# A change to a kernel

A Trainium2 kernel in raw Bass. Each change is traced through the code before it is run; then its result is given, and at the end why.

## The inputs

From the reference program:

~~~python
D_MODEL = 1024
BATCH = 1
SEQ = 256
DEPTH = 1
DEC_BATCH = 8
DEC_SEQ = 4
PAST_LEN = 2048
PAGE_SIZE = 128
HG_HEADS = 4
HG_DK = 128
HG_DV = 128
HG_WIDTH_K = HG_HEADS * HG_DK
HG_WIDTH_V = HG_HEADS * HG_DV
HG_CHUNK = 64
AT_HEADS = 8
AT_DH = 64
AT_WIDTH = AT_HEADS * AT_DH
MOBA_BLOCK = 256
MOBA_TOPK = 3
Q_BLOCK = 128
ROPE_THETA = 10000.0
D_FF = -(-8 * D_MODEL // (3 * 256)) * 256
EPS = 1e-6
IN_SIZES = (HG_WIDTH_K, HG_WIDTH_K, HG_WIDTH_V, HG_WIDTH_V, AT_WIDTH, AT_WIDTH, AT_WIDTH, D_MODEL, D_MODEL)
IN_COLS = sum(IN_SIZES)
kernel_name = "hybrid_hgrn2_moba_decoder_step"
_drawn_inputs = setup_inputs
def setup_inputs(seed: int = 0) -> dict:
    key = jax.random.key(seed)
    ks = jax.random.split(key, 24)
    f32 = jnp.float32
    n_pages = PAST_LEN // PAGE_SIZE
    n_pool = (5 * DEC_BATCH * n_pages + 3) // 4
    def nrm(k, shape, scale):
        return jax.random.normal(k, shape, f32) * scale
    def gain(k, shape):
        return 1.0 + 0.02 * jax.random.normal(k, shape, f32)
    page_table = jax.random.permutation(ks[7], n_pool)[:DEC_BATCH * n_pages].reshape(DEC_BATCH, n_pages).astype(jnp.int32)
    return {
        "x_prompt": nrm(ks[0], (BATCH, SEQ, D_MODEL), 1.0),
        "x_sample": nrm(ks[1], (DEC_BATCH, DEC_SEQ, D_MODEL), 1.0),
        "c_prompt": nrm(ks[2], (BATCH, D_MODEL), 1.0),
        "c_sample": nrm(ks[3], (DEC_BATCH, D_MODEL), 1.0),
        "state_hgrn": nrm(ks[4], (DEPTH, DEC_BATCH, HG_HEADS, HG_DK, HG_DV), 0.5),
        "cache_k": nrm(ks[5], (DEPTH, n_pool, PAGE_SIZE, AT_HEADS, AT_DH), 1.0),
        "cache_v": nrm(ks[6], (DEPTH, n_pool, PAGE_SIZE, AT_HEADS, AT_DH), 1.0),
        "page_table": page_table,
        "hg_lb": nrm(ks[8], (DEPTH + 1, HG_WIDTH_K), 1.0),
        "w_ada": nrm(ks[9], (DEPTH, D_MODEL, 6 * D_MODEL), 0.5 * D_MODEL ** -0.5),
        "b_ada": nrm(ks[10], (DEPTH, 6 * D_MODEL), 0.01),
        "g_pre1": gain(ks[11], (DEPTH, D_MODEL)),
        "g_post1": gain(ks[12], (DEPTH, D_MODEL)),
        "w_in": nrm(ks[13], (DEPTH, D_MODEL, IN_COLS), D_MODEL ** -0.5),
        "g_onorm": gain(ks[14], (DEPTH, HG_DV)),
        "w_proj_a": nrm(ks[15], (DEPTH, HG_WIDTH_V, D_MODEL), HG_WIDTH_V ** -0.5),
        "w_proj_b": nrm(ks[16], (DEPTH, AT_WIDTH, D_MODEL), AT_WIDTH ** -0.5),
        "w_out": nrm(ks[17], (DEPTH, D_MODEL, D_MODEL), D_MODEL ** -0.5),
        "g_pre2": gain(ks[18], (DEPTH, D_MODEL)),
        "g_post2": gain(ks[19], (DEPTH, D_MODEL)),
        "w_gu": nrm(ks[20], (DEPTH, D_MODEL, 2 * D_FF), D_MODEL ** -0.5),
        "w_down": nrm(ks[21], (DEPTH, D_FF, D_MODEL), D_FF ** -0.5),
    }
def setup_inputs(seed=0):
    import zlib
    import numpy as np
    out = dict(_drawn_inputs(seed))
    spreads = {}
    factors = {'g_pre1': 2.971, 'g_post1': 8.0, 'g_onorm': 8.0, 'g_pre2': 22.618, 'g_post2': 31.822}
    for name, (base, spread) in spreads.items():
        noise = np.random.default_rng([zlib.crc32(name.encode()), seed]).standard_normal(out[name].shape)
        drawn = base * np.exp(spread * noise) if base else spread * noise
        out[name] = __import__('jax').numpy.asarray(drawn.astype(out[name].dtype))
    for name, factor in factors.items():
        out[name] = (out[name] * factor).astype(out[name].dtype)
    return out
~~~

## The kernel

This version passes the check below. Parts that the changes do not touch are left out, as marked.

~~~python
from contextlib import ExitStack
import numpy as np
import concourse.bass as bass
from concourse import mybir
F32 = mybir.dt.float32
F32R = mybir.dt.float32r
I32 = mybir.dt.int32
U8 = mybir.dt.uint8
ALU = mybir.AluOpType
ACT = mybir.ActivationFunctionType
AX = mybir.AxisListType.X
P = 128
D = 1024
DT = D // P
TP = 256
NSEQ, TS = 8, 4
TSA = NSEQ * TS
T = TP + TSA
CC = 1 + NSEQ
HH, DK = 4, 128
AH, DH = 8, 64
PAIRS = AH // 2
PAST, PAGE = 2048, 128
NPG = PAST // PAGE
# ... lines 25 to 31 left out
PT_ = INW // P
# ... lines 33 to 35 left out
BC = 512
# ... lines 37 to 41 left out
R_ADA, R_PRE1, R_POST1, R_PRE2, R_POST2, R_LB, R_ON, R_ALL = 0, 48, 56, 64, 72, 80, 88, 89
def constants():
# ... lines 44 to 46 left out
    c["foldc"] = np.zeros((P, CC))
    for i in range(2 * CC):
        c["foldc"][i, i % CC] = 1
    c["ones"] = np.ones((P, P))
# ... lines 51 to 58 left out
    pos = np.concatenate([np.arange(TP), np.tile(PAST + np.arange(TS), NSEQ)]).astype(np.float32)
# ... lines 60 to 63 left out
    start = np.ones(T)
    start[[0, P]] = 0
    start[TP::TS] = 0
# ... lines 67 to 69 left out
    for r in range(32):
        for b in range(NSEQ):
            for k in range(r % TS + 1):
                own[r, b, b * TS + k] = 0
# ... lines 74 to 76 left out
    c["ownhead"] = (p[:, None] % 32 // TS == np.arange(AH)[None, :]).astype(float)
    c["sumheads"] = ((p[:, None] // 32 == np.arange(16)[None, :] // TS) & (p[:, None] % TS == np.arange(16)[None, :] % TS)).astype(float)
    c["seq"] = (p[:, None] // TS == np.arange(NSEQ)[None, :]).astype(float)
# ... lines 80 to 89 left out
def build(nc, inp, out):
    _, at = constants()
    NCONST = max(e for _, e in at.values())
    FIRST = at["eps"][1]
    base = (nc.sbuf_base + 31) // 32 * 32
    place = {}
    def sb(name, shape, dt=F32, over=None, off=0):
        nonlocal base
        size = int(np.prod(shape[1:])) * (1 if dt == U8 else 4)
        if over is None:
            o = base
            base += (size + 31) // 32 * 32
        else:
            o = place[over][0] + off
            assert off + size <= place[over][1], (name, off + size, place[over])
        place[name] = (o, size)
        return nc.alloc_sbuf_tensor_at(name, shape, dt, offset=o)
    const = sb("const", [P, NCONST])
    def C(name, rows=P):
        a, e = at[name]
        return const[0:rows, a:e]
    lvl = sb("lvl", [P, 8, P], U8)
    cols = sb("cols", [P, R_ALL])
    modT = sb("modT", [P, 48, CC])
    gain = sb("gain", [P, DT, CC])
    cst = sb("cst", [P, DT, 2 * CC], F32R)
    cs = sb("cs", [P, DT, CC])
    lbt = sb("lbt", [P, 6, HH])
    rs = sb("rs", [P, T])
    xT = sb("xT", [P, DT, T])
# ... lines 120 to 123 left out
    pgt = sb("pgt", [1, NSEQ * NPG], I32)
# ... lines 125 to 127 left out
    sb("a_area", [P, 2, DT, T])
    sb("s_area", [P, 2, DT, T])
# ... lines 130 to 133 left out
    TB = T * 4
# ... lines 135 to 137 left out
    proj = sb("proj", [P, PT_, T], F32, "proj_area")
    xtok = sb("xtok", [P, 3, D], F32, "proj_area")
    prow = sb("prow", [P, P], F32, "proj_area", 3 * D * 4)
    crow = sb("crow", [CC, D], F32, "proj_area", 3 * D * 4 + P * 4)
    h_hi = sb("h_hi", [P, DT, T], F32R, "a_area")
    h_lo = sb("h_lo", [P, DT, T], F32R, "a_area", DT * TB)
    h32 = sb("h32", [P, DT, T], F32, "s_area")
    sq = sb("sq", [P, DT, T], F32, "s_area", DT * TB)
    arow = sb("arow", [2 * CC, BC], F32, "w_area")
    lvl_i = sb("lvl_i", [P, 8, P], I32, "w_area", BC * 4)
# ... lines 148 to 152 left out
    S = sb("S", [P, NSEQ, SW], F32, "s_area")
# ... lines 154 to 173 left out
    m_hi = sb("m_hi", [P, DT, T], F32R, "a_area")
    m_lo = sb("m_lo", [P, DT, T], F32R, "a_area", DT * TB)
    f_hi = sb("f_hi", [P, DFF // P, T], F32R, "proj_area")
    f_lo = sb("f_lo", [P, DFF // P, T], F32R, "proj_area", DFF // P * TB)
    y2 = sb("y2", [P, DT, T], F32, "w_area")
    fa = sb("fa", [P, 2, T], F32, "w_area", DT * TB)
    fu = sb("fu", [P, 2, T], F32, "w_area", DT * TB + 2 * TB)
    ytok = sb("ytok", [P, 3, D], F32, "s_area")
    assert base <= nc.sbuf_usable_end, base
    ps = nc.alloc_psum_tensor("ps", [P, 8, 512], F32)
    made = {}
    def sem(name):
        if name not in made:
            made[name] = nc.alloc_semaphore(name)
        return made[name]
    def over(ap, axis, n):
        a = ap.unsqueeze(axis)
        shape = list(a.shape)
        shape[axis] = n
        return a.broadcast_to(shape)
    ident, ones, fold = C("ident"), C("ones"), C("fold")
    pools = {k: inp[k] for k in ("cache_k", "cache_v")}
    AQK = PAIRS
    NA = 46
    SAMP = slice(TP, T)
# ... lines 199 to 205 left out
    def w_src(name, row, col, rows=BK * P, width=BC):
        return inp[name][0, bass.ds(row, rows), bass.ds(col, width)].rearrange("(k p) n -> p k n", p=P)
    def slot4(s):
        return ring[:, s, :].rearrange("p (k n) -> p k n", n=BC)
    def load_pages(queue, pool, b, j, which, landed):
        for q in which:
            pg = queue.value_load(pgt[0:1, bass.ds(b * NPG + (4 * j + q), 1)], min_val=0, max_val=pools[pool].shape[1] - 1)
# ... lines 213 to 215 left out
    with block:
        @block.sync
        def _(sp):
            sp.dma_start(crow[0:1, :], inp["c_prompt"]).then_inc(sem("c_landed"), 16)
            sp.dma_start(crow[1:CC, :], inp["c_sample"]).then_inc(sem("c_landed"), 16)
# ... lines 221 to 227 left out
            with sp.Fori(0, 7) as i:
                for j, (kind, g0, k) in enumerate([("ada", 4, 0), ("ada", 4, 1), ("in", 1, 0), ("in", 1, 1)]):
# ... lines 230 to 239 left out
            sp.wait_ge(sem("table_landed"), 16)
# ... lines 241 to 251 left out
            for g in range(4):
                sp.dma_start(S0[:, 2 * g:2 * g + 2], inp["state_hgrn"][0, 2 * g:2 * g + 2].rearrange("b h d e -> d b h e")).then_inc(sem("s0_landed"), 16)
# ... lines 254 to 278 left out
                    load_gu(i * 4 + (n + j - NSLOT - 64 + 1), (n + j) % NSLOT, i * 2 + (1 + j // 2), j % 2)
            n += 20
            for cg in range(2):
                for c in range(6):
                    rows = min(BK, DFF // P - BK * c)
                    sp.wait_ge(sem("lo_split"), 2 * (n - NSLOT - 64 + 1))
                    sp.dma_start(slot4(n % NSLOT)[:, 0:rows, :], w_src("w_down", c * BK * P, cg * BC, rows=rows * P))\
                        .then_inc(sem(f"w_landed{n % NSLOT}"), 16)
                    n += 1
            for half in range(2):
                c = slice(half * 512, half * 512 + 512)
                for tt in (0, 2, 1):
                    sp.wait_ge(sem("y_tok1" if tt == 1 else "y_tok02"), half + 1 if tt == 1 else 2 * half + 1 + tt // 2)
                    if tt < 2:
                        sp.dma_start(out["y_prompt"][0, tt * P:(tt + 1) * P, c], ytok[:, tt, c]).then_inc(sem("y_stored"), 16)
                    else:
                        sp.dma_start(out["y_sample"].rearrange("b t d -> (b t) d")[:, c], ytok[0:TSA, 2, c]).then_inc(sem("y_stored"), 16)
# ... lines 296 to 305 stand in the diff
            pool.wait_ge(sem("lvl_ready"), 1)
            pool.wait_ge(sem("mod_rows_turned"), 12)
            pool.memset(Wq[:, :, :], 0.0).then_inc(sem("wq_zero"), 1)
            pool.wait_ge(sem("wq_zero"), 1)
            pool.wait_ge(sem("v_tok"), 1)
            pool.dma_start(out["v_prompt"][0, 0].rearrange("(t p) h d -> p t (h d)", p=P), vtok[:, 0:2, :]).then_inc(sem("v_stored"), 16)
            pool.dma_start(out["v_sample"][0].rearrange("b t h d -> (b t) (h d)"), vtok[0:TSA, 2, :]).then_inc(sem("v_stored"), 16)
            def queries(b, levels=0):
                if b >= 2:
                    pool.wait_ge(sem("kt_used"), 4 * (b - 1))
                for a in range(4):
                    rows = slice(32 * a, 32 * a + 32)
                    step = 2 * P + TS
                    dst = Wq[rows, b % 2, a * 32:a * 32 + AH * step].rearrange("p (h x) -> p h x", x=step)[:, :, 0:2 * P]
                    if a == 0 and b >= 2:
                        pool.wait_ge(sem("lv_diff"), min(levels + 2, 7))
                        if levels:
                            pool.wait_ge(sem("lv_ready"), levels)
                    ins = pool.tensor_copy(dst.rearrange("p h (c y) -> p h c y", y=P)[:, :, :, 0:TS],
                                           Qrep[rows].rearrange("p a s t -> p (a s) t").rearrange("p (h c) t -> p h c t", c=2)[:, :, :, b * TS:(b + 1) * TS])
# ... lines 326 to 337 left out
            def scale_level(li):
# ... lines 339 to 341 left out
                for half, src in ((1, proj[:, HQ:HQ + 4, :]), (0, proj[:, HF:HF + 4, :])):
                    sv = src[:, :, 0:r].rearrange("p h (n k) -> p h n k", k=2 * m)[:, :, :, half * m:half * m + m]
                    xv = x[:, :, 0:r].rearrange("p h (n k) -> p h n k", k=2 * m)[:, :, :, half * m:half * m + m]
                    ins = pool.tensor_tensor(xv, xv, sv, ALU.mult)
# ... lines 346 to 362 left out
                pool.wait_ge(sem("key_slots"), 4 * NSEQ - 3 + j)
                load_pages(pool, "cache_v", 0, j, [3], "v3_landed")
            with pool.Fori(1, NSEQ) as b:
                for j in range(4):
                    pool.wait_ge(sem("value_slots"), b * 4 + (j - 3))
                    load_pages(pool, "cache_v", b, j, [3], "v3_landed")
            pool.wait_ge(sem("v_stored"), 32)
            pool.wait_ge(sem("k_stored"), 32)
            h_lower(1)
        @block.scalar
        def _(act):
            step = [0]
            def link(ins):
                step[0] += 1
                ins.then_inc(sem("act_step"), 1)
                act.wait_ge(sem("act_step"), step[0])
# ... lines 379 to 392 stand in the diff
            def hi(w, landed, s, count, par, rows=BK):
                act.wait_ge(sem(f"{landed}{s}"), count)
                for half in range(2):
                    if not isinstance(w, int) or w >= 2:
                        act.wait_ge(sem("w_used"), w * 2 + (half - 3))
                    k = slice(half * rows // 2, (half + 1) * rows // 2)
                    act.activation(w_hi[:, par, k, :], slot4(s)[:, k, :], ACT.Copy).then_inc(sem("hi_split"), 1)
            def hi_a(n):
                hi(n, "w_landed", n % NSLOT, 16 * (n // NSLOT + 1), n % 2)
            def evac_ada(g, w):
                act.wait_ge(sem("w_used"), w * 2 + 2)
                if not isinstance(g, int) or g >= 1:
                    act.wait_ge(sem("mod_rows_turned"), g)
                act.activation(arow[:, :], ps[0:2 * CC, 4, :], ACT.Copy).then_inc(sem("ada_rows"), 1)
            def evac_in(g, w):
                for j in range(4):
# ... lines 409 to 412 left out
                    act.activation(proj[:, bass.ds(g * 4 + j, 1), :], ps[:, j:j + 1, 0:T], ACT.Copy).then_inc(sem("tile_out"), 1)
            def h_upper(time):
                for k in range(DT):
                    act.wait_ge(sem("h_ready"), time * DT + k + 1)
                    act.activation(h_hi[:, k, :], h32[:, k, :], ACT.Copy).then_inc(sem("h_hi"), 1)
            hi_a(0)
            hi_a(1)
            for k in range(0, DT, 2):
                act.wait_ge(sem("x_turned"), k + 2)
                act.activation(xT[:, k:k + 2, :], ps[:, k % 4:k % 4 + 2, 0:T], ACT.Copy).then_inc(sem("x_ready"), 1)
# ... lines 423 to 428 left out
            act.wait_ge(sem("x_sum"), 1)
            act.wait_ge(sem("const0_landed"), 16)
            act.activation(rs[:, :], ps[:, 7, 0:T], ACT.Sqrt, scale=1.0 / D, bias=C("eps")).then_inc(sem("root"), 1)
# ... lines 432 to 461 left out
            act.wait_ge(sem("table_landed"), 16)
# ... lines 463 to 469 left out
            act.activation(proj[:, HF:HF + 4, :], proj[:, HF:HF + 4, :], ACT.Sigmoid).then_inc(sem("sig_f"), 1)
# ... lines 471 to 479 left out
            act.activation(proj[:, UA:UA + 16, :], proj[:, UA:UA + 16, :], ACT.Sigmoid).then_inc(sem("sig_u"), 1)
            act.activation(proj[:, HG:HG + 4, :], proj[:, HG:HG + 4, :], ACT.Silu).then_inc(sem("silu_g"), 1)
            act.wait_ge(sem("f_ready"), 1)
            act.activation(hkt[:, :, :], proj[:, HF:HF + 4, :], ACT.Ln).then_inc(sem("logf"), 1)
# ... lines 484 to 541 left out
            link(act.activation(hb[:, :, SAMP], ps[:, 6, 0:HH * TSA].rearrange("p (h d) -> p h d", h=HH), ACT.Copy))
# ... lines 543 to 548 left out
            act.activation(hx[1][:, :, SAMP], ps[:, 6, 0:HH * TSA].rearrange("p (h d) -> p h d", h=HH), ACT.Sqrt, scale=1.0 / DK, bias=C("eps")).then_inc(sem("o_root"), 1)
# ... lines 550 to 552 left out
            def pa_pair(a):
                act.wait_ge(sem("pv_done"), 2 * a + 2)
                act.activation(proj[:, AQ + a, 0:TP], ps[:, 7, 0:TP], ACT.Copy).then_inc(sem("ob_p"), 1)
            for h in range(AH + 1):
# ... lines 557 to 560 left out
                if h == 5:
                    act.wait_ge(sem("oa_ready"), HH)
                    act.activation(oa_hi[:, :, :], proj[:, HQ:HQ + 4, :], ACT.Copy).then_inc(sem("oab_hi"), 1)
# ... lines 564 to 587 left out
            act.activation(ob_hi[:, :, :], proj[:, AQ:AQ + 4, :], ACT.Copy).then_inc(sem("oab_hi"), 1)
            def m_split(cg):
                act.wait_ge(sem("merged"), cg + 1)
                act.activation(m_hi[:, 4 * cg:4 * cg + 4, :], proj[:, UA + 4 * cg:UA + 4 * cg + 4, :], ACT.Copy).then_inc(sem("m_hi"), 1)
            def y_evac(cg):
                for j in range(4 * cg, 4 * cg + 4):
# ... lines 594 to 597 left out
                    act.activation(proj[:, j, :], ps[:, j % 4, 0:T], ACT.Copy).then_inc(sem("y1_out"), 1)
# ... lines 599 to 615 left out
            act.activation(rs[:, :], ps[:, 4, 0:T], ACT.Sqrt, scale=1.0 / D, bias=C("eps")).then_inc(sem("root"), 1)
            for k in range(DT):
                act.wait_ge(sem("x1_ready"), k + 1)
                act.activation(sq[:, k, :], xT[:, k, :], ACT.Square).then_inc(sem("x1_sq"), 1)
            act.wait_ge(sem("x1_sum"), 1)
            act.activation(rs[:, :], ps[:, 5, 0:T], ACT.Sqrt, scale=1.0 / D, bias=C("eps")).then_inc(sem("root"), 1)
# ... lines 622 to 641 left out
            def y2_evac(cg):
                for j in range(4):
# ... lines 644 to 647 left out
                    act.activation(y2[:, 4 * cg + j, :], ps[:, 4 * (1 - cg) + j, 0:T], ACT.Copy).then_inc(sem("y2_out"), 1)
# ... lines 649 to 659 left out
            act.activation(rs[:, :], ps[:, 4, 0:T], ACT.Sqrt, scale=1.0 / D, bias=C("eps")).then_inc(sem("root"), 1)
# ... lines 661 to 665 left out
        def _(dve):
            step = [0]
            def link(ins):
                step[0] += 1
                ins.then_inc(sem("dve_step"), 1)
                dve.wait_ge(sem("dve_step"), step[0])
            def lo(w, s, par, rows=BK):
                for half in range(2):
                    dve.wait_ge(sem("hi_split"), w * 2 + (half + 1))
                    k = slice(half * rows // 2, (half + 1) * rows // 2)
                    dve.tensor_tensor(w_lo[:, par, k, :], slot4(s)[:, k, :], w_hi[:, par, k, :].bitcast(F32), ALU.subtract).then_inc(sem("lo_split"), 1)
            def lo_a(n):
                lo(n, n % NSLOT, n % 2)
            def mod_add(g):
                dve.wait_ge(sem("mod_rows_turned"), g + 1)
                dve.tensor_tensor(modT[:, bass.ds(g * 4, 4), :], ps[:, 5, 0:4 * CC].rearrange("p (k c) -> p k c", c=CC),
                                  over(cols[:, bass.ds(g * 4 + R_ADA, 4)], 2, CC), ALU.add).then_inc(sem("mod_ready"), 1)
            def mark(ins):
                step[0] += 1
                ins.then_inc(sem("dve_step"), 1)
# ... lines 686 to 695 stand in the diff
                    if k + 1 < DT:
                        t.append(mark(dve.tensor_tensor(tmp[:, k + 1, 0:TP], src[:, k + 1, 0:TP], rs[:, 0:TP], ALU.mult)))
                    need(t[k])
                    if s is None:
                        ins = dve.scalar_tensor_tensor(dst[:, k, 0:TP], tmp[:, k, 0:TP], g[:, k, 0:1], dst[:, k, 0:TP], ALU.mult, ALU.add)
                    else:
                        ins = dve.tensor_scalar(dst[:, k, 0:TP], tmp[:, k, 0:TP], g[:, k, 0:1], s[:, k, 0:1], ALU.mult, ALU.add)
                    ins.then_inc(sem(done), 1)
            def part(k):
                return modT[:, 8 * k:8 * k + 8, :]
            dve.wait_ge(sem("c_hi"), 1)
            dve.tensor_tensor(cst[:, :, CC:2 * CC], cs[:, :, :], cst[:, :, 0:CC].bitcast(F32), ALU.subtract).then_inc(sem("c_lo"), 1)
            lo_a(0)
            lo_a(1)
            dve.wait_ge(sem("x_ready"), DT // 2)
            dve.tensor_tensor(sq[:, :, :], xT[:, :, :], xT[:, :, :], ALU.mult).then_inc(sem("x_sq"), 1)
            for g in range(1, 4):
# ... lines 713 to 724 stand in the diff
                lo(i * 4 + 10, 2, 0)
                lo(i * 4 + 11, 3, 1)
                lo(i * 4 + 12, 0, 0)
                lo(i * 4 + 13, 1, 1)
                mod_add(i + 4)
            lb0, lb1 = cols[:, R_LB:R_LB + 4], cols[:, R_LB + 4:R_LB + 8]
            link(dve.tensor_tensor(lbt[:, 0, :], lb0, lb1, ALU.max))
            dve.tensor_tensor(lbt[:, 1, :], lb0, lbt[:, 0, :], ALU.subtract)
            dve.tensor_tensor(lbt[:, 2, :], lb1, lbt[:, 0, :], ALU.subtract).then_inc(sem("lb_arg"), 1)
            for n in range(38, 42):
                lo_a(n)
            mod_add(11)
            lo_a(42)
            cosb, sinb = over(C("cos"), 1, 4), over(C("sin"), 1, 4)
            dve.wait_ge(sem("const1_landed"), 16)
            for j, (t0, scale) in enumerate(((AQ, DH ** -0.5), (AK, 1.0))):
                dve.wait_ge(sem("swapped"), j + 1)
                x = proj[:, t0:t0 + 4, :]
                link(dve.scalar_tensor_tensor(sq[:, 4 * j:4 * j + 4, :], ps[:, 4:8, 0:T], scale, sinb, ALU.mult, ALU.mult))
                dve.nop().then_inc(sem("swap_used"), 1)
                link(dve.scalar_tensor_tensor(x, x, scale, cosb, ALU.mult, ALU.mult))
                dve.tensor_tensor(x, x, sq[:, 4 * j:4 * j + 4, :], ALU.add).then_inc(sem("roped"), 1)
# ... lines 747 to 749 left out
            for pair in range(PAIRS):
                for hl in range(2):
                    rows = slice(64 * hl, 64 * hl + 64)
                    c = (2 * pair + hl) * TS
                    ins = dve.tensor_copy(Qbd[rows, pair, :, c:c + TS], proj[rows, AQ + pair, SAMP].rearrange("p (b t) -> p b t", t=TS))
# ... lines 755 to 757 left out
            link(dve.tensor_tensor(lbt[:, 3, :], lbt[:, 1, :], lbt[:, 2, :], ALU.add))
            link(dve.reciprocal(lbt[:, 3, :], lbt[:, 3, :]))
            link(dve.tensor_tensor(lbt[:, 4, :], lbt[:, 1, :], lbt[:, 3, :], ALU.mult))
            link(dve.tensor_scalar(lbt[:, 5, :], lbt[:, 4, :], -1.0, 1.0, ALU.mult, ALU.add))
# ... lines 762 to 766 left out
            dve.tensor_tensor(S[0:32, :, 512:SW], ps[0:32, 2, 0:256].rearrange("p (b k) -> p b k", b=NSEQ),
                              C("own", 32).rearrange("p (b k) -> p b k", b=NSEQ), ALU.add).then_inc(sem("own_out"), 1)
# ... lines 769 to 780 left out
            def block_sums(b):
                dve.wait_ge(sem("scores_out"), b + 1)
                dve.tensor_reduce(gpart[:, b * NB:(b + 1) * NB], cached[:, b], AX, ALU.add).then_inc(sem("gate_parts"), 1)
                dve.tensor_reduce(bmax[:, b * NB:(b + 1) * NB], cached[:, b], AX, ALU.max)
            def keep(gi):
# ... lines 786 to 789 left out
                mask = lvl[:, 7 if gi == 0 else li, :]
                b0 = 2 + 2 * (gi % 2)
                ins = dve.copy_predicated(hA[:, :, :, :].rearrange("p t h s -> p (t h) s"), over(mask, 1, 2 * HH),
                                          ps[:, b0:b0 + 2, :].rearrange("p t (h s) -> p (t h) s", h=HH))
                if gi == 0 or LEVELS[li] <= 2:
                    link(ins)
                    ins = dve.copy_predicated(hAs[:, :, :], over(mask[0:TSA, 0:TSA], 1, HH),
                                              ps[0:TSA, 6 + gi % 2, 0:HH * TSA].rearrange("p (h s) -> p h s", h=HH))
                ins.then_inc(sem("kept"), 1)
            kin, q = proj[:, HF:HF + 4, :], proj[:, HQ:HQ + 4, :]
# ... lines 800 to 803 left out
            for h in range(HH):
                ins = dve.tensor_scalar(proj[:, HF + h, :], proj[:, HF + h, :], lbt[:, 5, h:h + 1], lbt[:, 4, h:h + 1], ALU.mult, ALU.add)
# ... lines 806 to 809 left out
            dve.tensor_scalar(kin, kin, -1.0, 1.0, ALU.mult, ALU.add).then_inc(sem("kin_ready"), 1)
            for h in range(HH):
                ins = dve.tensor_tensor_scan(hb[:, h, :], C("carry"), hkt[:, h, :], 0.0, ALU.mult, ALU.add)
# ... lines 813 to 815 left out
            bp, bs = hb[:, :, 0:TP].rearrange("p h (n k) -> p h n k", k=P), hb[:, :, SAMP].rearrange("p h (n k) -> p h n k", k=TS)
            kp, ks = hkt[:, :, 0:TP].rearrange("p h (n k) -> p h n k", k=P), hkt[:, :, SAMP].rearrange("p h (n k) -> p h n k", k=TS)
            dve.tensor_tensor(kp, bp[:, :, :, P - 1:P].broadcast_to([P, HH, 2, P]), bp, ALU.subtract)
            dve.tensor_tensor(ks, bs[:, :, :, TS - 1:TS].broadcast_to([P, HH, NSEQ, TS]), bs, ALU.subtract).then_inc(sem("kd_ready"), 1)
# ... lines 820 to 824 left out
            link(dve.tensor_copy(stat[:, 332:332 + HH * NSEQ].rearrange("p (h b) -> p h b", h=HH),
                                 hqt[:, :, SAMP].rearrange("p h (b t) -> p h b t", t=TS)[:, :, :, TS - 1]))
            dve.tensor_tensor(hqt[:, :, :], hqt[:, :, :], q, ALU.mult).then_inc(sem("qt_ready"), 1)
# ... lines 828 to 830 left out
            dve.tensor_tensor(hkt[:, :, :], hkt[:, :, :], kin, ALU.mult).then_inc(sem("kt_ready"), 1)
# ... lines 832 to 847 left out
            g_m, g_n = over(g3, 2, NB), over(g3, 3, NB)
# ... lines 849 to 851 left out
            link(dve.tensor_tensor(cmp2[:, :, :, :], cmp2[:, :, :, :], over(C("tie").rearrange("p (n m) -> p n m", n=NB), 1, NSEQ), ALU.mult))
            link(dve.tensor_tensor(cmp1[:, :, :, :], cmp1[:, :, :, :], cmp2[:, :, :, :], ALU.add))
            link(dve.tensor_reduce(pen.rearrange(bn, b=NSEQ), cmp1[:, :, :, :], AX, ALU.add))
            link(dve.tensor_scalar(pen, pen, TOPK - 0.5, NEG, ALU.is_gt, ALU.mult))
            link(dve.tensor_tensor(bmax, bmax, pen, ALU.add))
# ... lines 857 to 862 left out
            def choose(b):
                dve.tensor_tensor(cached[:, b], cached[:, b], over(pen[:, b * NB:(b + 1) * NB], 2, 64), ALU.add).then_inc(sem("s_chosen"), 1)
# ... lines 865 to 867 left out
            dve.tensor_scalar(shift, ps[:, 1, 64:72], -1.0, None, ALU.mult).then_inc(sem("shift_ready"), 1)
# ... lines 869 to 875 left out
            def sample_values(h):
                dve.tensor_tensor(vms[:, :, :], over(hvs[:, h, :], 1, NSEQ), over(C("seq", TSA), 2, DK), ALU.mult).then_inc(sem("vm_ready"), 1)
            dve.wait_ge(sem("h_tok"), 1)
            sample_values(0)
            def sample_state(h):
# ... lines 881 to 883 left out
                eb = over(stat[:, 332 + NSEQ * h:332 + NSEQ * (h + 1)], 2, DK)
                link(dve.tensor_tensor(S0[:, :, h, :], S0[:, :, h, :], eb, ALU.mult))
                if h == 0:
                    for hh in range(HH):
                        ins = dve.scalar_tensor_tensor(Sfin[:, hh, :], D0[:, hh, :], stat[:, 328 + hh:329 + hh], ps[:, 7, hh * DK:(hh + 1) * DK], ALU.mult, ALU.add)
                    ins.then_inc(sem("state_p"), 1)
                dve.wait_ge(sem("ds_done"), h + 1)
                dve.tensor_tensor(S0[:, :, h, :], S0[:, :, h, :], ps[:, 2:4, :].rearrange("p t (b e) -> p (t b) e", e=DK), ALU.add).then_inc(sem("state_s"), 1)
# ... lines 892 to 894 left out
            link(dve.reciprocal(rden, ps[:, 1, 128:136]))
# ... lines 896 to 901 left out
            def o_normed(h):
# ... lines 903 to 905 left out
                link(dve.reciprocal(hx[1][:, h, :], hx[1][:, h, :]))
                link(dve.tensor_tensor(hb[:, h, :], hb[:, h, :], hx[1][:, h, :], ALU.mult))
                dve.scalar_tensor_tensor(proj[:, HQ + h, :], hb[:, h, :], cols[:, R_ON:R_ON + 1], proj[:, HG + h, :], ALU.mult, ALU.mult).then_inc(sem("oa_ready"), 1)
            def sample_out(g):
                dve.wait_ge(sem("v_summed"), g + 1)
                dve.scalar_tensor_tensor(om[:, :, :], ps[:, g, :].rearrange("p (h d) -> p h d", h=AH), rrow[:, g:g + 1],
                                         over(C("ownhead"), 2, DH), ALU.mult, ALU.mult).then_inc(sem("om_ready"), 1)
                dve.wait_ge(sem("ob_turned"), g + 1)
                dve.tensor_copy(proj[:, AQ:AQ + 4, TP + 16 * g:TP + 16 * g + 16], ps[:, (2, 7)[g], 0:64].rearrange("p (a t) -> p a t", a=PAIRS)).then_inc(sem("ob_s"), 1)
            def pa_mask(h):
# ... lines 916 to 919 left out
                dve.tensor_tensor(pa[:, h % 2, 0:P], ps[:, bank, 0:P], C("causal"), ALU.add)
                dve.tensor_copy(pa[:, h % 2, P:2 * P], ps[:, bank, P:2 * P])
                link(dve.tensor_tensor(pa[:, h % 2, 2 * P:3 * P], ps[:, bank, 2 * P:3 * P], C("causal"), ALU.add))
                dve.tensor_reduce(nmx[:, h % 2, 0:1], pa[:, h % 2, 0:P], AX, ALU.max, negate=True)
                dve.tensor_reduce(nmx[:, h % 2, 1:2], pa[:, h % 2, P:3 * P], AX, ALU.max, negate=True).then_inc(sem("pa_masked"), 1)
            def pa_norm(h):
                dve.wait_ge(sem("pa_exp"), h + 1)
                link(dve.reciprocal(den[:, h % 2, :], den[:, h % 2, :]))
                dve.tensor_scalar(pa[:, h % 2, 0:P], pa[:, h % 2, 0:P], den[:, h % 2, 0:1], None, ALU.mult)
                dve.tensor_scalar(pa[:, h % 2, P:3 * P], pa[:, h % 2, P:3 * P], den[:, h % 2, 1:2], None, ALU.mult).then_inc(sem("pa_ready"), 1)
            for h in range(AH):
# ... lines 931 to 936 left out
                if h == 5:
                    dve.wait_ge(sem("oab_hi"), 1)
                    dve.tensor_tensor(oa_lo[:, :, :], proj[:, HQ:HQ + 4, :], oa_hi[:, :, :].bitcast(F32), ALU.subtract).then_inc(sem("oab_lo"), 1)
# ... lines 940 to 942 left out
            def gated(cg, j):
                u = proj[:, (UA, UB)[j] + 4 * cg:(UA, UB)[j] + 4 * cg + 4, :]
                dve.wait_ge(sem("w_used"), 2 * (46 + 2 * cg + j + 1))
                dve.tensor_tensor(u, ps[:, 4 * j:4 * j + 4, 0:T], u, ALU.mult).then_inc(sem("gated"), 1)
            def merge(cg):
                ua, ub = proj[:, UA + 4 * cg:UA + 4 * cg + 4, :], proj[:, UB + 4 * cg:UB + 4 * cg + 4, :]
                dve.wait_ge(sem("gated"), 2 * cg + 2)
                dve.tensor_tensor(ua, ua, ub, ALU.add).then_inc(sem("merged"), 1)
            def m_lower(cg):
                dve.wait_ge(sem("m_hi"), cg + 1)
                dve.tensor_tensor(m_lo[:, 4 * cg:4 * cg + 4, :], proj[:, UA + 4 * cg:UA + 4 * cg + 4, :],
                                  m_hi[:, 4 * cg:4 * cg + 4, :].bitcast(F32), ALU.subtract).then_inc(sem("m_lo"), 1)
            def y1_squares(cg):
                for a, e in ((0, 4),) if cg == 0 else ((4, 5), (5, 6), (6, 7), (7, 8)):
                    dve.wait_ge(sem("y1_out"), e)
                    dve.tensor_tensor(proj[:, 8 + a:8 + e, :], proj[:, a:e, :], proj[:, a:e, :], ALU.mult).then_inc(sem("y1_sq"), 1)
# ... lines 959 to 961 left out
            dve.tensor_tensor(ob_lo[:, :, :], proj[:, AQ:AQ + 4, :], ob_hi[:, :, :].bitcast(F32), ALU.subtract).then_inc(sem("oab_lo"), 1)
            lo_b(47)
            dve.wait_ge(sem("sig_u"), 1)
            gated(0, 0)
            lo_b(48)
            gated(0, 1)
            merge(0)
            lo_b(49)
            m_lower(0)
            gated(1, 0)
            lo_b(50)
            gated(1, 1)
            merge(1)
            m_lower(1)
            lo_b(51)
            lo_b(52)
            y1_squares(0)
            lo_b(53)
# ... lines 980 to 994 stand in the diff
                dve.wait_ge(sem("f_lo"), g + 1)
                dve.tensor_tensor(fu[:, :, :], ps[:, base + 2:base + 4, 0:T], fa[:, :, :], ALU.mult).then_inc(sem("fu_ready"), 1)
            def f_lower(g):
                dve.wait_ge(sem("f_hi"), g + 1)
                dve.tensor_tensor(f_lo[:, bass.ds(g * 2, 2), :], fu[:, :, :], f_hi[:, bass.ds(g * 2, 2), :].bitcast(F32), ALU.subtract).then_inc(sem("f_lo"), 1)
            dve.nop().then_inc(sem("fu_ready"), 1)
            dve.nop().then_inc(sem("f_lo"), 1)
            with dve.Fori(0, 5) as i:
                lo(i * 4 + 56, 0, 0)
                product(i * 2, 0)
                lo(i * 4 + 57, 1, 1)
                f_lower(i * 2)
                lo(i * 4 + 58, 2, 0)
                product(i * 2 + 1, 4)
                lo(i * 4 + 59, 3, 1)
                f_lower(i * 2 + 1)
            def y2_squares(cg):
                for a, e in ((0, 4),) if cg == 0 else ((4, 5), (5, 6), (6, 7), (7, 8)):
                    dve.wait_ge(sem("y2_out"), e)
                    dve.tensor_tensor(sq[:, a:e, :], y2[:, a:e, :], y2[:, a:e, :], ALU.mult).then_inc(sem("y2_sq"), 1)
            def lo_d(i):
                lo_b(76 + i, 2 if i % 6 == 5 else BK)
            lo_d(0)
            product(10, 0)
            lo_d(1)
            f_lower(10)
            for i in range(2, 7):
                lo_d(i)
            lo_d(7)
            y2_squares(0)
            for i in range(8, 12):
# ... lines 1026 to 1034 stand in the diff
        @block.tensor
        def _(pe):
            def three(dst, lhs, x_hi, x_lo, first, last):
                h, l = lhs
                pe.matmul(dst, h, x_hi, start=first, stop=False)
                pe.matmul(dst, h, x_lo, start=False, stop=False)
                return pe.matmul(dst, l, x_hi, start=False, stop=last)
            def ada(w, par, k, g=None):
                if k == 0 and g is not None:
                    pe.wait_ge(sem("ada_rows"), g)
                for kt in range(BK):
                    if kt % 2 == 0:
                        pe.wait_ge(sem("lo_split"), w * 2 + (kt // 2 + 1))
                    c = k * BK + kt
                    pe.matmul(ps[0:2 * CC, 4, :], cst[:, c, :], w_hi[:, par, kt, :], start=c == 0, stop=False)
                    ins = pe.matmul(ps[0:2 * CC, 4, :], cst[:, c, :], w_lo[:, par, kt, :], start=False, stop=c == DT - 1)
                    if kt % 2 == 1:
                        ins.then_inc(sem("w_used"), 1)
            def turn_ada(g):
# ... lines 1054 to 1056 left out
                for j in range(4):
                    ins = pe.matmul(ps[:, 5, j * CC:(j + 1) * CC], arow[:, j * P:(j + 1) * P], C("foldc", 2 * CC), start=True, stop=True)
                ins.then_inc(sem("mod_rows_turned"), 1)
            def dense(w, par, x_hi, x_lo, kts, first, last, done, bank0=0, free=None, rows=BK):
                for half in range(2):
                    pe.wait_ge(sem("lo_split"), w * 2 + (half + 1))
                    for j in range(4):
# ... lines 1064 to 1070 left out
                        elif last and done and half == 1:
                            ins.then_inc(sem(done), 1)
            pe.wait_ge(sem("const0_landed"), 16)
            pe.wait_ge(sem("c_landed"), 32)
            for k in range(DT):
                ins = pe.transpose(ps[:, 7, k * CC:(k + 1) * CC], crow[:, k * P:(k + 1) * P], C("ident", CC)[:, 0:CC])
            ins.then_inc(sem("rows_turned"), 1)
            pe.wait_ge(sem("c_lo"), 1)
            ada(0, 0, 0)
            ada(1, 1, 1)
            pe.wait_ge(sem("x_landed"), 32)
            for k in range(DT):
                if k >= 4 and k % 2 == 0:
                    pe.wait_ge(sem("x_ready"), k // 2 - 1)
                for tt in range(3):
                    rows = P if tt < 2 else TSA
                    ins = pe.transpose(ps[:, k % 4, tt * P:tt * P + rows], xtok[0:rows, tt, k * P:(k + 1) * P], C("ident", rows)[:, 0:rows])
                ins.then_inc(sem("x_turned"), 1)
            pe.wait_ge(sem("par_landed"), 112)
            pe.transpose(ps[:, 6, 0:R_ALL], prow[0:R_ALL, :], C("ident", R_ALL)[:, 0:R_ALL]).then_inc(sem("rows_turned"), 1)
            for g in range(1, 4):
                ada(2 * g, 0, 0, g)
# ... lines 1093 to 1102 stand in the diff
            pe.wait_ge(sem("h_lo"), 8)
            dense(9, 1, h_hi, h_lo, 4, False, True, "tile_done")
            with pe.Fori(0, 7) as i:
                ada(i * 4 + 10, 0, 0, i + 4)
                ada(i * 4 + 11, 1, 1)
                dense(i * 4 + 12, 0, h_hi, h_lo, 0, True, False, "tile_done", free=("tile_out", i * 4))
                turn_ada(i + 4)
                dense(i * 4 + 13, 1, h_hi, h_lo, 4, False, True, "tile_done")
            ada(38, 0, 0, 11)
            ada(39, 1, 1)
            dense(40, 0, h_hi, h_lo, 0, True, False, "tile_done", free=("tile_out", 28))
            turn_ada(11)
            dense(41, 1, h_hi, h_lo, 4, False, True, "tile_done")
            def swap(j, t0):
                if j:
                    pe.wait_ge(sem("swap_used"), 1)
                for k in range(4):
                    ins = pe.matmul(ps[:, 4 + k, 0:T], C("swap"), proj[:, t0 + k, :], start=True, stop=True)
                ins.then_inc(sem("swapped"), 1)
            def to_tokens(t0, done):
                for tt in range(3):
                    rows = P if tt < 2 else TSA
                    for a in range(PAIRS):
                        ins = pe.transpose(ps[0:rows, 4 + tt, a * P:(a + 1) * P], proj[:, t0 + a, tt * P:tt * P + rows], ident)
                ins.then_inc(sem(done), 1)
            pe.wait_ge(sem("tile_out"), 32)
            pe.wait_ge(sem("mod_ready"), 12)
            pe.wait_ge(sem("const1_landed"), 16)
# ... lines 1131 to 1138 left out
            for i in range(4):
                ins = pe.matmul(ps[:, 7, i * P:(i + 1) * P], C(f"spread{i}"), proj[:, AQ:AQ + 4, SAMP], start=True, stop=True)
# ... lines 1141 to 1146 left out
            for b in range(NSEQ):
                for a in range(PAIRS):
                    ins = pe.matmul(ps[0:32, 2, b * TSA:(b + 1) * TSA], Qbd[:, a, b, :], proj[:, AK + a, SAMP], start=a == 0, stop=a == PAIRS - 1)
# ... lines 1150 to 1177 left out
            def turn_hgrn():
                pe.wait_ge(sem("kt_ready"), 1)
                for x, b0 in ((hkt, 2), (proj[:, HI:HI + 4, :], 4)):
# ... lines 1181 to 1186 left out
            def gram(gi):
# ... lines 1188 to 1194 left out
                left, right = (proj[:, HF:HF + 4, :], proj[:, HQ:HQ + 4, :]) if gi == 0 else (hx[li % 2], hx[li % 2])
# ... lines 1196 to 1198 left out
                if gi == 0 or LEVELS[li] <= 2:
                    for h in range(HH):
                        ins = pe.matmul(ps[0:TSA, 6 + gi % 2, h * TSA:(h + 1) * TSA], left[:, h, SAMP], right[:, h, SAMP], start=True, stop=True)
# ... lines 1202 to 1208 left out
            def hgrn_out():
                pe.wait_ge(sem("d0_ready"), 1)
                pe.wait_ge(sem("qt_ready"), 1)
                for h in range(HH):
                    for tt in range(2):
                        dst = ps[:, 4 + tt, h * P:(h + 1) * P]
                        pe.matmul(dst, hvtok[:, tt, h, :], hA[:, tt, h, :], start=True, stop=tt == 0)
                        if tt:
                            pe.matmul(dst, D0[:, h, :], hqt[:, h, P:TP], start=False, stop=True)
            def hgrn_sample_out(h):
                pe.wait_ge(sem("s0_landed"), 64)
                pe.matmul(ps[:, 6, h * TSA:(h + 1) * TSA], hvs[:, h, :], hAs[:, h, :], start=True, stop=False, skip_group_check=True)
                for b in range(NSEQ):
                    c = h * TSA + b * TS
                    ins = pe.matmul(ps[:, 6, c:c + TS], S0[:, b, h, :], hqt[:, h, TP + b * TS:TP + (b + 1) * TS], start=False, stop=b == NSEQ - 1, skip_group_check=True)
# ... lines 1224 to 1232 left out
            def o_sum():
                pe.wait_ge(sem("o_sq"), 1)
                for tt in range(3):
                    n = P if tt < 2 else TSA
                    ins = pe.matmul(ps[:, 4 + tt, 0:HH * n], ones, hx[0][:, :, tt * P:tt * P + n], start=True, stop=True)
# ... lines 1238 to 1247 left out
            def pa_scores(h):
# ... lines 1249 to 1254 left out
                qt, kt = proj[rows, AQ + h // 2, :], proj[rows, AK + h // 2, :]
# ... lines 1256 to 1313 left out
            for cg in range(2):
                for j, (x_hi, x_lo) in enumerate(((oa_hi, oa_lo), (ob_hi, ob_lo))):
# ... lines 1316 to 1325 left out
            def sum_squares(src, which, first, last, bank, done, each=None):
                for i, k in enumerate(which):
                    if each:
                        pe.wait_ge(sem(each[0]), each[1] + i + 1)
                    ins = pe.matmul(ps[:, bank, 0:T], ones, src[:, k, :], start=k == first, stop=k == last)
                if which[-1] == last:
                    ins.then_inc(sem(done), 1)
            y1sq = proj[:, 8:16, :]
# ... lines 1334 to 1337 left out
            pe.wait_ge(sem("y1_sq"), 1)
# ... lines 1339 to 1341 left out
            sum_squares(sq, range(0, 8), 0, 7, 5, "x1_sum", ("x1_sq", 0))
# ... lines 1343 to 1347 left out
            pe.wait_ge(sem("root"), 3)
# ... lines 1349 to 1355 left out
            for cg in range(2):
                for c in range(6):
# ... lines 1358 to 1365 left out
                    if cg == 1 and c == 1:
                        pe.wait_ge(sem("y2_sq"), 1)
                        sum_squares(sq, range(0, 4), 0, 7, 4, "y2_sum")
            sum_squares(sq, range(4, 8), 0, 7, 4, "y2_sum", ("y2_sq", 1))
            pe.wait_ge(sem("y2_out"), 8)
            for k in range(DT):
                pe.wait_ge(sem("x2_ready"), k + 1)
                for tt in range(3):
                    rows = P if tt < 2 else TSA
                    ins = pe.transpose(ps[0:rows, YB[tt] + k // 4, (k % 4) * P:(k % 4 + 1) * P], xT[:, k, tt * P:tt * P + rows], ident)
                if k % 4 == 3:
                    ins.then_inc(sem("y_turned"), 1)
INPUTS = ["x_prompt", "x_sample", "c_prompt", "c_sample", "state_hgrn", "cache_k", "cache_v", "page_table", "hg_lb",
          "w_ada", "b_ada", "g_pre1", "g_post1", "w_in", "g_onorm", "w_proj_a", "w_proj_b", "w_out", "g_pre2", "g_post2",
          "w_gu", "w_down"]
OUTPUTS = {
    "y_prompt": (1, TP, D), "y_sample": (NSEQ, TS, D),
    "state_p": (1, 1, HH, DK, DK), "state_s": (1, NSEQ, HH, DK, DK),
    "k_prompt": (1, 1, TP, AH, DH), "v_prompt": (1, 1, TP, AH, DH),
    "k_sample": (1, NSEQ, TS, AH, DH), "v_sample": (1, NSEQ, TS, AH, DH),
}
def kernel(**inputs):
# ... lines 1388 to 1393 left out
    arrays["const"] = constants()[0]
    arrays["lvl"] = level_masks()
    inp = {k: nc.dram_tensor(k, a.shape, mybir.dt.from_np(a.dtype), kind="ExternalInput").ap() for k, a in arrays.items()}
    out = {k: nc.dram_tensor("out_" + k, s, F32, kind="ExternalOutput").ap() for k, s in OUTPUTS.items()}
    build(nc, inp, out)
    r = run_bass_kernel_spmd(nc, [arrays], core_ids=[0]).results[0]
    return tuple(r["out_" + k] for k in OUTPUTS)
~~~

## The check

Each version is built for the chip and then run in the instruction-level simulator with its race detector on. The run must end, and the outputs must be finite and agree with the reference within bounds. A version can fail by a data race, a semaphore race, a deadlock, NaN or inf, wrong values, a read of memory that it has not written, or a refusal by the build. The simulator fills memory that was never written with NaN and refuses most reads of bytes that still belong to an earlier tile.

## Change 1, to the kernel above

~~~diff
--- before.py
+++ after.py
@@ -296,10 +296,23 @@
             sp.wait_ge(sem("y_stored"), 96)
         @block.gpsimd
         def _(pool):
+            pool.dma_start(prow[R_ADA:R_ADA + 48, :], inp["b_ada"].rearrange("o (r n) -> (o r) n", n=P)).then_inc(sem("par_landed"), 16)
+            for r, name in ((R_PRE1, "g_pre1"), (R_POST1, "g_post1"), (R_PRE2, "g_pre2"), (R_POST2, "g_post2")):
+                pool.dma_start(prow[r:r + 8, :], inp[name].rearrange("o (r n) -> (o r) n", n=P)).then_inc(sem("par_landed"), 16)
+            pool.dma_start(prow[R_LB:R_LB + 8, :], inp["hg_lb"].rearrange("o (r n) -> (o r) n", n=P)).then_inc(sem("par_landed"), 16)
+            pool.dma_start(prow[R_ON:R_ON + 1, :], inp["g_onorm"]).then_inc(sem("par_landed"), 16)
+            pool.dma_start(pgt[:, :], inp["page_table"].rearrange("(o a) b -> o (a b)", o=1)).then_inc(sem("table_landed"), 16)
+            pool.dma_start(const[:, FIRST:], inp["const"][:, FIRST:]).then_inc(sem("const1_landed"), 16)
+            pool.dma_start(lvl_i[:, :, :], inp["lvl"]).then_inc(sem("lvl_landed"), 16)
             def h_lower(time):
                 for k in range(DT):
                     pool.wait_ge(sem("h_hi"), time * DT + k + 1)
                     pool.tensor_tensor(h_lo[:, k, :], h32[:, k, :], h_hi[:, k, :].bitcast(F32), ALU.subtract).then_inc(sem("h_lo"), 1)
+            pool.wait_ge(sem("x_sq"), 1)
+            for i, n in enumerate((4, 2, 1)):
+                if i:
+                    pool.wait_ge(sem("x_folded"), i)
+                pool.tensor_tensor(sq[:, 0:n, :], sq[:, 0:n, :], sq[:, n:2 * n, :], ALU.add).then_inc(sem("x_folded"), 1)
             h_lower(0)
             pool.wait_ge(sem("lvl_landed"), 16)
             pool.tensor_copy(lvl[:, :, :], lvl_i[:, :, :]).then_inc(sem("lvl_ready"), 1)
@@ -379,14 +392,6 @@
             act.dma_start(const[:, 0:FIRST], inp["const"][:, 0:FIRST]).then_inc(sem("const0_landed"), 16)
             act.dma_start(xtok[:, 0:2, :], inp["x_prompt"][0].rearrange("(t p) d -> p t d", p=P)).then_inc(sem("x_landed"), 16)
             act.dma_start(xtok[0:TSA, 2, :], inp["x_sample"].rearrange("b t d -> (b t) d")).then_inc(sem("x_landed"), 16)
-            act.dma_start(prow[R_ADA:R_ADA + 48, :], inp["b_ada"].rearrange("o (r n) -> (o r) n", n=P)).then_inc(sem("par_landed"), 16)
-            for r, name in ((R_PRE1, "g_pre1"), (R_POST1, "g_post1"), (R_PRE2, "g_pre2"), (R_POST2, "g_post2")):
-                act.dma_start(prow[r:r + 8, :], inp[name].rearrange("o (r n) -> (o r) n", n=P)).then_inc(sem("par_landed"), 16)
-            act.dma_start(prow[R_LB:R_LB + 8, :], inp["hg_lb"].rearrange("o (r n) -> (o r) n", n=P)).then_inc(sem("par_landed"), 16)
-            act.dma_start(prow[R_ON:R_ON + 1, :], inp["g_onorm"]).then_inc(sem("par_landed"), 16)
-            act.dma_start(pgt[:, :], inp["page_table"].rearrange("(o a) b -> o (a b)", o=1)).then_inc(sem("table_landed"), 16)
-            act.dma_start(const[:, FIRST:], inp["const"][:, FIRST:]).then_inc(sem("const1_landed"), 16)
-            act.dma_start(lvl_i[:, :, :], inp["lvl"]).then_inc(sem("lvl_landed"), 16)
             act.wait_ge(sem("rows_turned"), 1)
             link(act.activation(cs[:, :, :], ps[:, 7, 0:DT * CC].rearrange("p (k c) -> p k c", c=CC), ACT.Silu))
             act.activation(cst[:, :, 0:CC], cs[:, :, :], ACT.Copy).then_inc(sem("c_hi"), 1)
@@ -686,10 +691,12 @@
                 return step[0]
             def need(n):
                 dve.wait_ge(sem("dve_step"), n)
-            def normed(dst, src, tmp, g, s, done):
+            def normed(dst, src, tmp, g, s, root, done):
                 sv = lambda x: x[:, :, SAMP].rearrange("p k (b t) -> p k b t", t=TS)
-                link(dve.tensor_tensor(tmp[:, :, SAMP], src[:, :, SAMP], over(rs[:, SAMP], 1, DT), ALU.mult))
-                link(dve.tensor_tensor(sv(tmp), sv(tmp), over(g[:, :, 1:CC], 3, TS), ALU.mult))
+                link(dve.tensor_tensor(sv(tmp), sv(src), over(g[:, :, 1:CC], 3, TS), ALU.mult))
+                dve.wait_ge(sem("root"), root)
+                link(dve.reciprocal(rs[:, :], rs[:, :]))
+                link(dve.tensor_tensor(tmp[:, :, SAMP], tmp[:, :, SAMP], over(rs[:, SAMP], 1, DT), ALU.mult))
                 at = mark(dve.tensor_tensor(sv(dst), sv(tmp), sv(dst) if s is None else over(s[:, :, 1:CC], 3, TS), ALU.add))
                 t = [mark(dve.tensor_tensor(tmp[:, 0, 0:TP], src[:, 0, 0:TP], rs[:, 0:TP], ALU.mult))]
                 for k in range(DT):
@@ -713,12 +720,10 @@
                 lo_a(2 * g)
                 lo_a(2 * g + 1)
                 mod_add(g - 1)
-            dve.wait_ge(sem("root"), 1)
-            link(dve.reciprocal(rs[:, :], rs[:, :]))
             mod_add(3)
             dve.wait_ge(sem("mod_ready"), 4)
             link(dve.scalar_tensor_tensor(gain[:, :, :], part(1), 1.0, over(cols[:, R_PRE1:R_PRE1 + DT], 2, CC), ALU.add, ALU.mult))
-            normed(h32, xT, sq, gain, part(0), "h_ready")
+            normed(h32, xT, sq, gain, part(0), 1, "h_ready")
             lo_a(8)
             lo_a(9)
             with dve.Fori(0, 7) as i:
@@ -980,15 +985,11 @@
             lo_b(54)
             y1_squares(1)
             link(dve.tensor_tensor(gain[:, :, :], part(2), over(cols[:, R_POST1:R_POST1 + DT], 2, CC), ALU.mult))
-            dve.wait_ge(sem("root"), 2)
-            link(dve.reciprocal(rs[:, :], rs[:, :]))
-            normed(xT, proj[:, 0:8, :], proj[:, 8:16, :], gain, None, "x1_ready")
+            normed(xT, proj[:, 0:8, :], proj[:, 8:16, :], gain, None, 2, "x1_ready")
             lo_b(55)
             dve.wait_ge(sem("x1_ready"), DT)
             link(dve.scalar_tensor_tensor(gain[:, :, :], part(4), 1.0, over(cols[:, R_PRE2:R_PRE2 + DT], 2, CC), ALU.add, ALU.mult))
-            dve.wait_ge(sem("root"), 3)
-            link(dve.reciprocal(rs[:, :], rs[:, :]))
-            normed(h32, xT, sq, gain, part(3), "h_ready")
+            normed(h32, xT, sq, gain, part(3), 3, "h_ready")
             def product(g, base):
                 dve.wait_ge(sem("silu_done"), g + 1)
                 dve.wait_ge(sem("w_used"), g * 4 + 112)
@@ -1026,9 +1027,7 @@
                 lo_d(i)
             y2_squares(1)
             link(dve.tensor_tensor(gain[:, :, :], part(5), over(cols[:, R_POST2:R_POST2 + DT], 2, CC), ALU.mult))
-            dve.wait_ge(sem("root"), 4)
-            link(dve.reciprocal(rs[:, :], rs[:, :]))
-            normed(xT, y2, y2, gain, None, "x2_ready")
+            normed(xT, y2, y2, gain, None, 4, "x2_ready")
             for half in range(2):
                 dve.wait_ge(sem("y_turned"), half + 1)
                 dve.tensor_copy(ytok[:, 1, half * 512:(half + 1) * 512], ps[:, YB[1] + half, :]).then_inc(sem("y_tok1"), 1)
@@ -1093,10 +1092,8 @@
                 turn_ada(g - 1)
                 ada(2 * g + 1, 1, 1)
                 if g == 1:
-                    pe.wait_ge(sem("x_sq"), 1)
-                    for k in range(DT):
-                        ins = pe.matmul(ps[:, 7, 0:T], ones, sq[:, k, :], start=k == 0, stop=k == DT - 1)
-                    ins.then_inc(sem("x_sum"), 1)
+                    pe.wait_ge(sem("x_folded"), 3)
+                    pe.matmul(ps[:, 7, 0:T], ones, sq[:, 0, :], start=True, stop=True).then_inc(sem("x_sum"), 1)
             turn_ada(3)
             pe.wait_ge(sem("h_lo"), 4)
             dense(8, 0, h_hi, h_lo, 0, True, False, "tile_done")
~~~

### Trace

1. Hunks in diff order.
   - gpsimd: gains seven `par_landed` DMAs (into `prow`), `table_landed` (`pgt`), `const1_landed` (`const[:, FIRST:]`), `lvl_landed` (`lvl_i`). It also gains three folding adds on `sq`, with `x_sq` waited and `x_folded` incremented.
   - scalar: the same DMAs leave.
   - vector `normed`: gains argument `root`. It writes `tmp` at SAMP from `src` times `g`, then waits `root`, takes the reciprocal of `rs`, then multiplies `tmp` by `rs`.
   - vector, four call sites: the `root` waits and reciprocals before the calls are removed, and `root` 1, 2, 3, 4 is passed.
   - tensor: eight `ones` matmuls over `sq` become one over `sq[:, 0, :]`, after `x_folded` 3; bank 7, `x_sum`.

2. Moved DMAs. `par_landed` gets 1 + 4 + 1 + 1 = 7 increments of 16 = 112, matching `pe.wait_ge(sem("par_landed"), 112)`. `table_landed`, `const1_landed` and `lvl_landed` keep one increment of 16 each, with waits of 16. The destinations are unchanged, and plain copies from the GpSimd queue are legal. Could pool be stuck before issuing them? They are the first instructions of its block, so no wait precedes them. This place closes.

3. Fold on pool. `x_sq` reaches 1 after DVE squares all of `sq`. Trip i=0, n=4: `sq[:, 0:4]` += `sq[:, 4:8]`, `x_folded` = 1. Trip i=1, n=2: wait 1, slots 0:2 += 2:4, count 2. Trip i=2, n=1: wait 2, slot 0 += slot 1, count 3. The result is the sum of eight squares in slot 0. Input and output partitions match per core, and each trip waits on the previous semaphore. All operands are in SBUF. One `start=True, stop=True` matmul then gives the same column sums as eight accumulated ones.

4. Is there a cycle? Pool waits for DVE's `x_sq`, which needs `x_ready`, which needs PE transposes and ACT copies that precede `ada(2, ...)`. PE waits `x_folded` 3 at g == 1. DVE's mod_adds need PE's `turn_ada`, which comes after that. Pool waits for nothing later than `x_sq`, so no cycle forms.

5. `normed` call 1: `normed(h32, xT, sq, gain, part(0), 1, "h_ready")`. The first instruction now writes `sq[:, :, SAMP]` before `root` 1. Can PE or pool still be reading `sq`? Before the call DVE runs `mod_add(3)`, which does `dve.wait_ge(sem("mod_rows_turned"), 4)`. The fourth increment comes from `turn_ada(3)`, which in the PE stream follows the `x_sum` matmul of g == 1. The tensor engine page states that matmuls start and complete in program order, so that read is done. Pool's accesses finished before `x_folded` 3, which PE waited for. The old `root` wait is not needed for this write, and call 1 closes.

6. Arithmetic of `normed`: old SAMP was (src·rs)·g and new is (src·g)·(1/root). These agree up to rounding. `rs` is made by the linked reciprocal before its first read, and the prompt columns read `rs` after it. `over(g[:, :, 1:CC], 3, TS)` keeps the same [P, 8, 8, 4] shape.

7. `normed` call 2: `normed(xT, proj[:, 0:8, :], proj[:, 8:16, :], gain, None, 2, "x1_ready")`. Here `tmp` is `proj[:, 8:16]`, the squares `y1_squares` writes: `dve.tensor_tensor(proj[:, 8 + a:8 + e, :], ...).then_inc(sem("y1_sq"), 1)`. On PE, `y1sq = proj[:, 8:16, :]` is the moving operand of `sum_squares`, which reads `src[:, k, :]`, all T = 288 columns, including 256..287. Formerly `root` 2 came first; that Sqrt reads bank 4, the sum's destination in the printed lines, so it followed PE's reads.

8. What now lies between the squares and the first write? DVE order is `lo_b(54)`, `y1_squares(1)`, the linked `gain` op, then `dve.tensor_tensor(sv(tmp), sv(src), over(g...), ALU.mult)`. For slots 4..7, `y1_squares(1)` runs pieces (4,5), (5,6), (6,7), (7,8), each waiting only `y1_out` 5, 6, 7, 8 from ACT. The last leaves `y1_sq` = 5. The `gain` op waits only `dve_step`, DVE's own counter. No wait on PE follows.

9. Could an earlier wait still imply that PE read the squares? PE can read slot 15 only after `y1_sq` is incremented for it, which is after `lo_b(54)` and after every `y1_out` wait. So nothing DVE waited for earlier can follow that read. The omitted PE lines cannot order it either, because the missing wait would have to be on DVE, whose lines between the two writes are all printed. PE's read of `proj[:, 15, 256:288]` and DVE's overwrite with src·gain are unordered. The sum in bank 4 may take the new values.

10. Call 3: `normed(h32, xT, sq, gain, part(3), 3, "h_ready")`. ACT writes `sq[:, k, :]` with `ACT.Square` after `x1_ready` k+1, and PE sums them into bank 5 after `x1_sq`. DVE waits its own `x1_ready` DT and the linked `gain`, then writes `sq[:, :, SAMP]` before `root` 3. ACT's squares for the last k and PE's reads are not awaited: a write against a write, and a write against a read. This is a second fault of the same kind.

11. Call 4: `normed(xT, y2, y2, gain, None, 4, "x2_ready")`. `tmp` is `y2`; the squares are in `sq`, so PE's sum does not read `y2`. ACT's `y2` writes are covered by `y2_out` 8 in `y2_squares(1)`. DVE's squares of `y2` are earlier on DVE, and the linked `gain` op comes after them. In-place src·g, then ·rs, is sound. This one closes.

12. Weighing: the moved DMAs, fold, call 1 and call 4 hold. Calls 2 and 3 have lost the only wait that put the scratch write behind PE's sum, and in call 3 behind ACT's squares too. Both are missing orders on every schedule. Wrong values would be only a consequence, so the race detector should speak first, at `proj[:, 8:16, SAMP]`. Forecast: a data race.

Verdict before the run: it fails with a data race (chance of passing: 3 in 100).

### Result

The version failed with a data race.

~~~text
RaceCondition: Single-core race (core 0)
WRITE(proj_76) without proper synchronization with prior op READ(proj_76) which is PE instruction #2677, but this WRITE is only synchronized with PE instructions through #2676.
Prior Instruction I-6444 :  PE Matmult wait:S[y1_sq]>=2 out=[dt.float32@ps_set+2048:[[4096, 128], [1, 288]]] in=[dt.float32@proj_76_set+3456:[[12672, 128], [1, 288]], dt.float32@const_49_set+137:[[2384, 128], [1, 128]]] start_tensor_calc=False stop_tensor_calc=False tile_size=(128, 128) tile_position=(0, 0) 
Current Instruction I-3815 : DVE TensorTensor wait:S[dve_step]>=69 out=[dt.float32@proj_76_set+2560:[[12672, 128], [288, 8], [1, 32]]] in=[dt.float32@proj_76_set+256:[[12672, 128], [288, 8], [1, 32]], dt.float32@gain_53_set+1:[[72, 128], [9, 8], [1, 8], [0, 4]]] op=AluOpType.mult  update:S[dve_step]++1
~~~

## Trying a fix

Steps 7 to 9 found it: I-3815 writes `proj` from 2560, slot 8 column 256, while PE's #2677 reads slot 12 from 3456. Step 10 names the twin in `sq`. A repair needs scratch holding no squares; `proj[:, 0:8, :]` serves both calls and keeps the early multiply.

~~~diff
--- before.py
+++ after.py
@@ -986,9 +986,9 @@
             y1_squares(1)
             link(dve.tensor_tensor(gain[:, :, :], part(2), over(cols[:, R_POST1:R_POST1 + DT], 2, CC), ALU.mult))
-            normed(xT, proj[:, 0:8, :], proj[:, 8:16, :], gain, None, 2, "x1_ready")
+            normed(xT, proj[:, 0:8, :], proj[:, 0:8, :], gain, None, 2, "x1_ready")
             lo_b(55)
             dve.wait_ge(sem("x1_ready"), DT)
             link(dve.scalar_tensor_tensor(gain[:, :, :], part(4), 1.0, over(cols[:, R_PRE2:R_PRE2 + DT], 2, CC), ALU.add, ALU.mult))
-            normed(h32, xT, sq, gain, part(3), 3, "h_ready")
+            normed(h32, xT, proj[:, 0:8, :], gain, part(3), 3, "h_ready")
             def product(g, base):
                 dve.wait_ge(sem("silu_done"), g + 1)
~~~

Call 2 now works in place, as call 4 does: `y1_out` 8 and the linked `gain` op precede the write, and PE sums only slots 8 to 15. Call 3 reuses those slots after `x1_ready` 8. `f_hi` shares the bytes, but its data depend on `h32` through `h_ready`. No count or space total changes. The remaining risk is a left-out reader of slots 0 to 7, which looks unlikely. Chance of passing: 92 in 100.

The patched version passed the check.

The patched version passes, so the reported race is gone; it was not run on a chip. Scratch that holds no squares is not the only repair, as the try says: a wait for `root` ahead of the first multiply would also order the write, but would give up the early multiply. The patch cures the fault: the early multiplies stay ahead of their `root` waits and no wait is added, so nothing of the change is given up. The third call's edit was never tested alone, so the run does not prove that it was needed. That `f_hi` depends on `h_ready` rests partly on left-out lines, as does the absence of another reader.

## Why change 1 failed

A buffer that another engine still reads may be written only behind a wait that follows that read; the linked `gain` op on `dve_step` is DVE's own counter. The original kernel was protected by `dve.wait_ge(sem("root"), 2)` ahead of the call. The Trainium skill's architecture overview calls unsynchronised access by two engines a real hazard, so a chip could sum overwritten squares (not run).

The trace in hindsight. Steps 7 to 9 decided it. The message names slot 12, the first of the unordered reads; step 9 argued from slot 15, equally unordered.

Step 4 is false in "DVE's mod_adds need PE's `turn_ada`, which comes after that": `turn_ada(0)` is issued before the g == 1 wait on `x_folded`. There is still no cycle, because DVE's `x_sq` precedes every `mod_add`.

Step 7 rested on a left-out line for the `sum_squares` call on `y1sq`; the message settles it with bank 4 (2048 = 4·512).

The second fault, step 10, was not reached by the failing run. The patched version removes it as well, since the third call no longer takes `sq` as scratch.

To carry over. When an operation is moved ahead of a semaphore wait, check whether that wait also protected the operation's scratch output from another engine's pending reads or writes, at each call site and with its actual buffers.
